# A change to a kernel

A Trainium2 kernel in Tile. Each change is traced through the code before it is run; then its result is given, and at the end why.

## The inputs

From the reference program:

~~~python
D_MODEL = 1024
BATCH = 1
SEQ = 256
DEPTH = 2
CHUNK = 64
Q_BLOCK = 128
EPS = 1e-6
A_HEADS = 8
A_NOPE = 64
A_ROPE = 32
A_VDIM = 64
A_QLORA = 256
A_KVLORA = 128
ROPE_THETA = 10000.0
B_HEADS = 4
B_DIM = 64
POOL_WINDOWS = (2, 4, 8, 16)
POOL_CH = 64
A_WIDTH = A_HEADS * A_VDIM
B_WIDTH = B_HEADS * B_DIM
C_WIDTH = len(POOL_WINDOWS) * POOL_CH
D_MIX = A_WIDTH + B_WIDTH + C_WIDTH
A_IN = A_QLORA + A_KVLORA + A_ROPE
B_IN = 3 * B_WIDTH
D_IN = A_IN + B_IN + C_WIDTH
N_GROUPS = 4
EXPERTS_PER_GROUP = 8
TOP_K_INNER = 2
D_EXPERT = 256
kernel_name = 'hybrid_mla_stickbreak_pool_hmoe'
_drawn_inputs = setup_inputs
def setup_inputs(seed: int = 0) -> dict:
    key = jax.random.key(seed)
    ks = jax.random.split(key, 20)
    L, D = DEPTH, D_MODEL
    def nrm(k, shape, fan_in):
        return jax.random.normal(k, shape, jnp.float32) * (fan_in ** -0.5)
    def gain(k, shape):
        return 1.0 + 0.02 * jax.random.normal(k, shape, jnp.float32)
    return {
        'x': jax.random.normal(ks[0], (BATCH, SEQ, D), jnp.float32),
        'norm1_g': gain(ks[1], (L, D)),
        'w_in': nrm(ks[2], (L, D, D_IN), D),
        'q_norm_g': gain(ks[3], (L, A_QLORA)),
        'w_uq': nrm(ks[4], (L, A_QLORA, A_HEADS * (A_NOPE + A_ROPE)), A_QLORA),
        'kv_norm_g': gain(ks[5], (L, A_KVLORA)),
        'w_ukv': nrm(ks[6], (L, A_KVLORA, A_HEADS * (A_NOPE + A_VDIM)), A_KVLORA),
        'pool_w': nrm(ks[7], (L, len(POOL_WINDOWS), POOL_CH, POOL_CH), POOL_CH),
        'pool_scale': gain(ks[8], (L, C_WIDTH)),
        'w_out': nrm(ks[9], (L, D_MIX, D), D_MIX),
        'norm2_g': gain(ks[10], (L, D)),
        'w_group': nrm(ks[11], (L, D, N_GROUPS), D),
        'b_group': 0.01 * jax.random.normal(ks[12], (L, N_GROUPS), jnp.float32),
        'w_expert': nrm(ks[13], (L, D, N_GROUPS * EXPERTS_PER_GROUP), D),
        'b_expert': 0.01 * jax.random.normal(ks[14], (L, N_GROUPS * EXPERTS_PER_GROUP), jnp.float32),
        'w_gate': nrm(ks[15], (L, N_GROUPS, EXPERTS_PER_GROUP, D, D_EXPERT), D),
        'w_up': nrm(ks[16], (L, N_GROUPS, EXPERTS_PER_GROUP, D, D_EXPERT), D),
        'w_down': nrm(ks[17], (L, N_GROUPS, EXPERTS_PER_GROUP, D_EXPERT, D), D_EXPERT),
        'final_g': gain(ks[18], (D,)),
    }
def setup_inputs(seed=0):
    import zlib
    import numpy as np
    out = dict(_drawn_inputs(seed))
    spreads = {}
    factors = {'q_norm_g': 8.0, 'kv_norm_g': 2.823, 'b_group': 3.026, 'final_g': 8.481, 'b_expert': 3.218}
    for name, (base, spread) in spreads.items():
        noise = np.random.default_rng([zlib.crc32(name.encode()), seed]).standard_normal(out[name].shape)
        drawn = base * np.exp(spread * noise) if base else spread * noise
        out[name] = __import__('jax').numpy.asarray(drawn.astype(out[name].dtype))
    for name, factor in factors.items():
        out[name] = (out[name] * factor).astype(out[name].dtype)
    return out
~~~

## The kernel

This version passes the check below. Parts that the changes do not touch are left out, as marked.

~~~python
from collections import deque
from contextlib import ExitStack
import numpy as np
import concourse.bass as bass
import concourse.tile as tile
from concourse import mybir
F32 = mybir.dt.float32
F32R = mybir.dt.float32r
I32 = mybir.dt.int32
U32 = mybir.dt.uint32
AF = mybir.ActivationFunctionType
OP = mybir.AluOpType
AX = mybir.AxisListType
L, S, D = 2, 256, 1024
NH, NE, CAP = 8, 32, 32
WIN = (2, 4, 8, 16)
EPS = 1e-6
BIG = 1e30
NSLOT = 23
AHEAD = 3
NV = 61
TAIL = 4
SM_UK, SM_UV, SM_PW, SM_RT = 0, 512, 1024, 1280
class Null:
    def __getattr__(self, name):
        return self
    def __call__(self, *args, **kwargs):
        return self
    __getitem__ = __call__
class Ring:
    def __init__(self, nc, pool, plan):
        self.nc, self.pool, self.plan = nc, pool, plan
        self.idle = deque(range(NSLOT))
        self.stream, self.issued, self.now = [], 0, 0
        self.live, self.first, self.spans = {}, {}, {}
    def tile(self, dtype):
        i = self.idle.popleft()
        return i, self.pool.tile([128, 2048], dtype, name=f"slot{i}", tag=f"slot{i}")
    def tick(self):
        self.now += 1
        while self.plan and self.issued < len(self.stream) and self.plan[self.issued] <= self.now:
            name, src, then = self.stream[self.issued]
            self.live[name] = i, t = self.tile(F32)
# ... lines 44 to 54 left out
    def take(self, name, dtype=F32):
        if self.plan:
            self.live[name] = self.tile(dtype)
        self.tick()
        self.first[name] = self.now
        return self.live[name][1] if self.plan else self.pool
    def get(self, name):
        self.tick()
        self.first.setdefault(name, self.now)
        return self.live[name][1] if self.plan else self.pool
    def drop(self, *names):
        for n in names:
            if self.plan:
                self.idle.append(self.live.pop(n)[0])
            self.spans.setdefault(n, []).append((self.first.pop(n), self.now + 1))
        self.tick()
    def rehearsed(self):
        used = np.zeros(self.now + 3, int)
        for v in self.spans.values():
            for a, b in v:
                used[a:b] += 1
# ... lines 76 to 84 left out
def v3(t, a, b, c0=0):
    return t[:, c0:c0 + a * b].rearrange("p (a b) -> p a b", a=a)
class Net:
    def __init__(self, tc, ctx, a, plan):
# ... lines 89 to 91 left out
        big = into(tc.tile_pool(name="big", bufs=1))
        cst = into(tc.tile_pool(name="cst", bufs=1))
        self.sm = into(tc.tile_pool(name="sm", bufs=2))
        psp = into(tc.tile_pool(name="ps", bufs=1, space=bass.MemoryType.PSUM))
        into(tc.manual_schedule())
        self.ps = psp.tile([128, 8, 512], F32, name="ps")
        self.x = big.tile([128, 2, D], F32, name="x")
        self.ss, self.xq = None, {}
        self.ring = r = Ring(nc, big, plan)
        self.feed, self.ready = deque(), deque()
        def load_x(q):
            return lambda: nc.sync.dma_start(self.x[:, :, q * 256:q * 256 + 256], a["x"][q])
        def add(name, src, *then):
            r.stream.append((name, src, then))
        def w(l, k, *idx, then=()):
            for i in idx:
                add(f"{k}{i}.{l}", a[k][l, i], *then)
        def we(l, g, *idx):
            for i in idx:
                add(f"we{g * 12 + i}.{l}", a["we"][(l * 8 + g) * 12 + i])
# ... lines 112 to 135 left out
        c = lambda n, *s, dt=F32: cst.tile([128, *s], dt, name=n)
# ... lines 137 to 150 left out
        g.affine_select(self.lower, self.ones, pattern=[[1, 128]], compare_op=OP.is_gt, fill=0.0,
                        base=0, channel_multiplier=-1)
        nc.vector.tensor_scalar(self.nones, self.ones, -1.0, None, op0=OP.mult)
        nc.vector.tensor_scalar(self.ntri, self.lower, 1.0, None, op0=OP.subtract)
        g.memset(self.tq[0:64, 0], -(96.0 ** -0.5))
# ... lines 156 to 167 left out
    def tables(self):
        q, a = self.nc.sync, self.a
        q.dma_start(self.tk, a["tk"])
        q.dma_start(self.tq[64:128, 0], a["tq"])
        q.dma_start(self.tq[0:64, 1], a["tq"])
        q.dma_start(self.band, a["band"])
    def mm(self, out, lhsT, rhs, start, stop):
        self.nc.tensor.matmul(out, lhsT, rhs, start=start, stop=stop, skip_group_check=True)
    def warm(self, n, bank):
        for _ in range(n):
            self.mm(self.ps[:, bank, 0:128], self.ones, self.ident, True, True)
    def mm3(self, out, a, b, start, stop):
        self.mm(out, a[0], b[0], start, False)
        self.mm(out, a[0], b[1], False, False)
        self.mm(out, a[1], b[0], False, stop)
    def parts(self, hi, lo, in_, scale=None, pool=False):
        V = self.nc.gpsimd if pool else self.nc.vector
        self.ev("v" if pool else "a", hi, in_, scale)
        if scale is None:
            V.tensor_tensor(lo, in_, hi.bitcast(F32), op=OP.subtract)
        else:
            V.scalar_tensor_tensor(lo, in_, scale, hi.bitcast(F32), op0=OP.mult, op1=OP.subtract)
    def weights(self, l):
        add = lambda name, c, n, last, how=0: self.feed.append((f"{name}.{l}", c, n, last, how))
# ... lines 192 to 201 left out
        for c in (6, 7, 4, 5, 0, 1, 2, 3):
            for n in range(2):
                add(f"wo{c // 2}", c % 2 * 1024 + n * 512, 512, c % 2 + n == 2)
        self.wbuf = [v3(self.ring.take(n, F32R), 4, 512) for n in ("wH", "wL")]
        self.turns = 0
    def split(self, ahead=AHEAD):
        while self.feed and len(self.ready) <= ahead:
            name, c, n, last, how = self.feed.popleft()
            piece = self.ring.get(name)[:, c:c + n]
            hl = [b[:, self.turns % 4, 0:n] for b in self.wbuf]
            self.parts(*hl, piece, pool=self.turns % 2 and not how)
            self.turns += 1
            self.ready.append(hl)
            if last:
                self.ring.drop(name)
    def weight(self, ahead=AHEAD):
        self.split(ahead)
        return self.ready.popleft()
    def tr(self, out, in_):
        self.nc.tensor.transpose(out, in_, self.ident)
    def ev(self, eng, out, in_, scale=None):
        nc = self.nc
        if eng == "a":
            nc.scalar.activation(out, in_, AF.Copy, scale=1.0 if scale is None else scale)
        elif scale is None:
            nc.vector.tensor_copy(out, in_)
        else:
            nc.vector.tensor_scalar(out, in_, scale, None, op0=OP.mult)
    def square(self, eng, junk, in_, acc):
        if eng == "a":
            self.nc.scalar.activation(junk, in_, AF.Square, accum_out=acc)
        else:
            self.nc.vector.scalar_tensor_tensor(junk, in_, 1.0, in_, op0=OP.mult, op1=OP.mult, accum_out=acc)
    def squares(self, q, junk, engines="aa"):
        if q == 0:
            self.ss = self.sm.tile([128, 2, 4], F32, name="ss")
        for t in range(2):
            self.square(engines[t], junk[:, t * 256:t * 256 + 256], self.x[:, t, q * 256:q * 256 + 256],
                        self.ss[:, t, q:q + 1])
    def inv_rms(self, name):
        nc = self.nc
        s = self.sm.tile([128, 2], F32, name="s")
        r = self.sm.tile([128, 2], F32, name=name)
        nc.vector.tensor_reduce(s, self.ss, axis=AX.X, op=OP.add)
        nc.vector.tensor_scalar(s, s, 1.0 / D, EPS, op0=OP.mult, op1=OP.add)
        nc.gpsimd.tensor_tensor(r, s, self.half[:, 0:2], op=OP.pow)
        return r
    def arrive(self, l, q):
        if q == 0:
            self.xp = [v3(self.ring.take(n, F32R), 8, 256) for n in ("xH", "xL")]
            self.cw = self.ring.take("cw")
            self.weights(l)
        xH, xL = self.xp
        b = self.ps[:, 3]
        for t in range(2):
            for i in range(2):
                k = 2 * q + i
                self.tr(b[:, i * 256 + t * 128:i * 256 + t * 128 + 128], self.x[:, t, k * 128:k * 128 + 128])
        for i in range(2):
            k = 2 * q + i
            self.parts(xH[:, k], xL[:, k], b[:, i * 256:i * 256 + 256], self.vec[:, l, k:k + 1])
            if k == 0:
                self.split(0)
    def measure(self, l, q):
        self.squares(q, self.cw, "av")
        if q == 3:
            self.r1 = self.inv_rms("r1")
    def scales(self):
        V, r1 = self.nc.vector, self.r1
        self.rb2 = r1[:, :, None].to_broadcast([128, 2, 2])
        self.rr = self.sm.tile([128, 2, 2], F32, name="rr")
        V.tensor_tensor(self.rr, self.rb2, self.rb2, op=OP.mult)
        V.tensor_tensor(self.rr, self.rr, self.widths[:, None, :].to_broadcast([128, 2, 2]), op=OP.mult)
    def project_in(self, l, q, part):
        ps, w, k = self.ps, self.weight(AHEAD - (q == 1 and part == 3)), 2 * q + part % 2
        if part < 2:
            for i, j in ((0, 0), (0, 1), (1, 0)):
                for t in range(2):
                    self.mm(ps[:, 4 + t, 0:416], self.xp[i][:, k, t * 128:t * 128 + 128], w[j], k + i + j == 0,
                            k == 7 and i == 1)
        else:
            for b in range(4):
                self.mm3(ps[:, b // 2, b % 2 * 256:b % 2 * 256 + 256], [p[:, b * 128:b * 128 + 128] for p in w],
                         [x[:, k] for x in self.xp], k == 0 and b % 2 == 0, k == 7)
        if q == 3:
            (self.scales, self.latents, self.rescale, self.heads)[part]()
    def latents(self):
        V, G, ps = self.nc.vector, self.nc.gpsimd, self.ps
        sq, self.s2 = (self.sm.tile([128, 2, 2], F32, name=n) for n in ("sq", "s2"))
        for t in range(2):
            for j, c in enumerate((slice(0, 256), slice(256, 384))):
                self.square("a", self.cw[:, 512 + t * 256:768 + t * 256][:, 0:c.stop - c.start], ps[:, 4 + t, c],
                            sq[:, t, j:j + 1])
        V.tensor_tensor(sq, sq, self.rr, op=OP.mult)
        V.tensor_scalar(sq, sq, EPS, None, op0=OP.add)
        G.tensor_tensor(self.s2, sq, self.half.rearrange("p (a b) -> p a b", a=2), op=OP.pow)
        self.dg, self.tkr = v3(self.cw, 2, 128, 1024), v3(self.cw, 2, 64, 1664)
        for t in range(2):
            V.tensor_scalar(self.dg[:, t], self.ident, self.r1[:, t:t + 1], None, op0=OP.mult)
        V.tensor_tensor(self.tkr, self.tk, self.r1[:, :, None].to_broadcast([128, 2, 64]), op=OP.mult)
    def rescale(self):
        V, ps, cw, s2 = self.nc.vector, self.ps, self.cw, self.s2
        V.tensor_tensor(s2, s2, self.rb2, op=OP.mult)
        for t in range(2):
            self.mm(ps[:, 3, t * 128:t * 128 + 128], self.ones, self.dg[:, t], True, True)
        self.bw = self.ring.take("bw")
        rb = self.rb = v3(self.bw, 2, 256)
        for j, f in enumerate((0.125, 1.0)):
            self.nc.scalar.activation(rb[:, j], ps[:, 3, 0:256], AF.Copy, scale=f)
        self.cn, self.krot = v3(cw, 2, 384), v3(cw, 2, 128, 768)
        kt, p = v3(cw, 2, 64, 1792), ps[:, 4:6]
        for t in range(2):
            for j, c in enumerate((slice(0, 256), slice(256, 384))):
                self.ev("va"[t], self.cn[:, t, c], p[:, t, c], s2[:, t, j:j + 1])
        for o, i, n in ((0, 384, 32), (32, 400, 16), (48, 384, 16)):
            V.tensor_tensor(kt[:, :, o:o + n], p[:, :, i:i + n], self.tkr[:, :, o:o + n], op=OP.mult)
        V.tensor_tensor(self.krot.rearrange("p t (a b) -> p t a b", a=4),
                        kt[:, :, None, 0:32].to_broadcast([128, 2, 4, 32]),
                        kt[:, :, None, 32:64].to_broadcast([128, 2, 4, 32]), op=OP.add)
    def heads(self):
        self.qk = v3(self.bw, 4, 256, 512)
        for b in range(2):
            self.nc.vector.tensor_tensor(self.qk[:, 2 * b:2 * b + 2], v3(self.ps[:, b], 2, 256),
                                         self.rb[:, b:b + 1].to_broadcast([128, 2, 256]), op=OP.mult)
    def mixers(self, l):
        nc, ps, ring, vec = self.nc, self.ps, self.ring, self.vec
        sm, mm, mm3, ev, tr = self.sm, self.mm, self.mm3, self.ev, self.tr
        V, A, G = nc.vector, nc.scalar, nc.gpsimd
        cn, krot, qk, r1 = self.cn, self.krot, self.qk, self.r1
        vt = ring.take("vt")
        va, vu = v3(vt, 2, 512), v3(vt, 2, 512, 1024)
        def values_in(ks):
            for k in ks:
                w = self.weight()
                for t in range(2):
                    mm3(ps[:, 6 + t], [x[:, k, t * 128:t * 128 + 128] for x in self.xp], w, k == 0, k == 7)
        values_in(range(1))
        for t in range(2):
            for j in range(2):
                tr(ps[:, 4, j * 256 + t * 128:j * 256 + t * 128 + 128], cn[:, t, j * 128:j * 128 + 128])
            tr(ps[:, 5, t * 128:t * 128 + 128], cn[:, t, 256:384])
            tr(ps[:, 5, 256 + t * 128:256 + t * 128 + 128], krot[:, t])
        values_in(range(1, 2))
        zb = ps[:, 0:4]
        for j in range(2):
            for k in range(2):
                for h in (2 * j, 2 * j + 1):
                    r = slice(64 * (h % 2), 64 * (h % 2) + 64)
                    mm(zb[:, h, (0, 256)[k]:(256, 384)[k]], qk[r, 2 + j, k * 128:k * 128 + 128],
                       qk[r, j, k * 128:256], k == 0, True)
        ring.drop("cw", "bw")
        sp = v3(ring.take("sp"), 4, 384)
        def earlier(s):
            d = s.rearrange("p (b q) -> p b q", b=3)[:, 0::2]
            G.affine_select(d, d, pattern=[[0, 2], [1, 128]], compare_op=OP.is_gt, fill=0.0, base=0,
                            channel_multiplier=-1)
        cT = ring.take("cT", F32R)
        cq, ck = [v3(cT, 2, 256, i * 768) for i in range(2)], [cT[:, i * 768 + 512:i * 768 + 768] for i in range(2)]
        kT = ring.take("kT")
        kv = v3(kT, 8, 256)
        self.parts(*ck, ps[:, 5, 0:256], vec[:, l, 18:19])
        for j in range(2):
            self.parts(cq[0][:, j], cq[1][:, j], ps[:, 4, j * 256:j * 256 + 256], vec[:, l, 16 + j:17 + j])
        ev("a", kv[64:128, 0::2], ps[64:128, 5, None, 256:512].to_broadcast([64, 4, 256]))
        ev("v", kv[0:64, 1::2], ps[0:64, 5, None, 256:512].to_broadcast([64, 4, 256]))
        for h in (0, 2):
            hs = slice(h, h + 2)
            values_in((2 + h,))
            A.activation(sp[:, hs], zb[:, hs, 0:384], AF.Abs)
            values_in((3 + h,))
            A.activation(sp[:, hs], sp[:, hs], AF.Exp, scale=-1.0)
            values_in((4 + h,) if h else ())
            A.activation(sp[:, hs], sp[:, hs], AF.Ln, bias=1.0)
            for i in (h, h + 1):
                V.scalar_tensor_tensor(sp[:, i], zb[:, i, 0:384], 0.0, sp[:, i], op0=OP.max, op1=OP.add)
                earlier(sp[:, i])
        values_in((7,))
        ring.drop("xH", "xL")
        for t in range(2):
            ev("av"[t], vu[:, t], ps[:, 6 + t], r1[:, t:t + 1])
        w = self.weight()
        for j in range(2):
            b = ps[:, 4 + j]
            for e in range(2):
                c = (2 * j + e) * 128
                mm3(b[:, e * 256:e * 256 + 256], [p[:, c:c + 128] for p in w], ck, True, True)
            ev("a", kv[0:64, 4 * j:4 * j + 4:2], v3(b, 2, 256)[0:64])
            ev("v", kv[64:128, 4 * j + 1:4 * j + 4:2], v3(b, 2, 256)[64:128])
        w = self.weight()
        for t in range(2):
            mm3(ps[:, 6 + t], [p[:, t * 128:t * 128 + 128] for p in ck], w, True, True)
            ev("av"[t], va[:, t], ps[:, 6 + t])
        qT = ring.take("qT")
        qv = v3(qT, 8, 256)
        for j in range(4):
            b, w = ps[:, (4, 5, 6, 7)[j]], [p.rearrange("p (r e c) -> p r e c", r=2, e=2) for p in self.weight()]
            for e in range(2):
                for rc in range(2):
                    mm3(b[:, e * 256:e * 256 + 256], [p[:, rc, e] for p in w], [p[:, rc] for p in cq],
                        rc == 0, rc == 1)
            V.tensor_tensor(qv[:, 2 * j:2 * j + 2], v3(b, 2, 256), self.tq, op=OP.mult)
            if j == 1:
                sH, sL = (v3(ring.take(n, F32R), 4, 384) for n in ("sH", "sL"))
            if j % 2:
                hs = slice(j - 1, j + 1)
                A.activation(sH[:, hs], sp[:, hs], AF.Copy)
                G.tensor_tensor(sL[:, hs], sp[:, hs], sH[:, hs].bitcast(F32), op=OP.subtract)
        ring.drop("cT")
        pw, pt, dT = v3(ring.take("pw"), 5, 384), v3(ring.take("pt"), 2, 384), v3(ring.get("pt"), 2, 256, 768)
        low, sums = sm.tile([128, 8, 2], F32, name="low"), sm.tile([128, 8, 2], F32, name="sums")
        spans = (slice(0, 128), slice(128, 384))
        def scores(h):
            b, s = ps[:, 4 + h % 2], pw[:, h % 4]
            mm(b[:, 0:128], qv[:, h, 0:128], kv[:, h, 0:128], True, True)
            mm(b[:, 128:384], qv[:, h, 128:256], kv[:, h], True, True)
            for j, c in enumerate(spans):
                V.tensor_tensor_reduce(s[:, c], b[:, c], self.mask[:, 128 - 128 * j:256], 1.0, BIG, OP.add, OP.min,
                                       low[:, h, j:j + 1])
        def exps(h):
            s = pw[:, h % 4]
            for j, c in enumerate(spans):
                A.activation(s[:, c], s[:, c], AF.Exp, scale=-1.0, bias=low[:, h, j:j + 1],
                             accum_out=sums[:, h, j:j + 1])
        def normalise(j):
            hs = slice(2 * j, 2 * j + 2)
            V.reciprocal(sums[:, hs], sums[:, hs])
            for h in (2 * j, 2 * j + 1):
                for i, c in enumerate(spans):
                    V.tensor_scalar(pw[:, h % 4, c], pw[:, h % 4, c], sums[:, h, i:i + 1], None, op0=OP.mult)
        def turn(h):
            b = ps[:, (6, 4)[h % 2]]
            for j in range(3):
                tr(b[:, j * 128:j * 128 + 128], pw[:, h % 4, j * 128:j * 128 + 128])
            ev("av"[h % 2], pt[:, h % 2], b[:, 0:384])
        def values(o, h, v, p):
            r = slice(64 * (h % 2), 64 * (h % 2) + 64)
            c = slice(h * 64, h * 64 + 64)
            mm(o[r, 0:256], v[:, 0, c], p[:, 0:256], True, False)
            mm(o[r, 128:256], v[:, 1, c], p[:, 256:384], False, True)
        for h in range(2):
            scores(h)
            exps(h)
        def between(h):
            for p in (sH, sL):
                mm(zb[:, h, 0:384], self.ntri, p[:, h], False, False)
                mm(zb[:, h, 128:256], self.nones, p[:, h, 256:384], False, p is sL)
        for h in (0, 2):
            between(h)
            between(h + 1)
            A.activation(sp[:, h:h + 2], zb[:, h:h + 2, 0:384], AF.Exp)
            for i in (h, h + 1):
                earlier(sp[:, i])
        ring.drop("sH", "sL")
        mixed = [v3(ring.take(n, F32R), 8, 256) for n in ("mH", "mL")]
        mH, mL = mixed
        small = ring.get(f"sm.{l}")
        for wi in range(4):
            o = ps[64 * (wi % 2):64 * (wi % 2) + 64, 6, wi // 2 * 256:wi // 2 * 256 + 256]
            u0, u1 = (vu[:, t, 256 + wi * 64:320 + wi * 64] for t in range(2))
            bd = self.band[:, wi]
            mm(o[:, 0:128], u0, bd[:, 0:128], True, True)
            mm(o[:, 144:256], u1, bd[:, 16:128], True, True)
            mm(o[:, 128:144], u1, bd[:, 144:160], True, False)
            mm(o[:, 128:144], u0, bd[:, 128:144], False, True)
        ev("v", dT, v3(ps[:, 6], 2, 256))
        normalise(0)
        scores(2)
        for j in range(2):
            mm(ps[:, 7, j * 256:j * 256 + 256], small[:, SM_PW + j * 128:SM_PW + j * 128 + 128], dT[:, j], True, True)
        for j in range(2):
            self.parts(mH[:, 6 + j], mL[:, 6 + j], ps[:, 7, j * 256:j * 256 + 256], vec[:, l, 19 + j:20 + j])
        scores(3)
        turn(0)
        exps(2)
        exps(3)
        wr = v3(small, 8, 36, SM_RT)
        V.tensor_tensor(wr, wr, vec[:, l, 8:16, None].to_broadcast([128, 8, 36]), op=OP.mult)
        po = ps[:, 0:4]
        def project(c, w=None, ts=range(2), ns=range(2)):
            for n in ns:
                wn = w[n] if w else self.weight()
                for t in ts:
                    mm3(po[:, 2 * t + n], [m[:, c, t * 128:t * 128 + 128] for m in mixed], wn, c == 6, c == 3)
        project(6)
        normalise(1)
        turn(1)
        project(7)
        for h in range(4):
            values(ps[:, 7, h // 2 * 256:h // 2 * 256 + 256], h, vu, sp[:, h])
        self.parts(mH[:, 4:6], mL[:, 4:6], v3(ps[:, 7], 2, 256))
        ring.drop("sp")
        for j in range(4):
            if j < 2:
                scores(2 * j + 4)
                scores(2 * j + 5)
            for h in (2 * j, 2 * j + 1):
                values(ps[:, 7, 0:256], h, va, pt[:, h % 2])
            self.parts(mH[:, j], mL[:, j], ps[:, 7, 0:256])
            if j < 3:
                turn(2 * j + 2)
                turn(2 * j + 3)
            if j < 2:
                exps(2 * j + 4)
                exps(2 * j + 5)
            if j == 1:
                ring.drop("qT", "kT")
            project((4, 5, 0, 1)[j])
            if j < 2:
                normalise(j + 2)
        ring.drop("pw", "pt", "vt")
        return project
    def route(self, l, project):
        nc, ps, ring, vec, sm = self.nc, self.ps, self.ring, self.vec, self.sm
        V, A, G, mm = nc.vector, nc.scalar, nc.gpsimd, self.mm
        T = lambda n, *s: sm.tile([128, *s], F32, name=n, bufs=1)
        tt = V.tensor_tensor
        ws = [[self.weight() for _ in range(2)] for _ in range(2)]
        hn, xT = ring.take("hn"), ring.take("x2")
        hv, xv = v3(hn, 2, D), v3(xT, 2, D)
        wr = v3(ring.get(f"sm.{l}"), 8, 36, SM_RT)
        s4, r2, lT = T("s4", 2, 2), T("r2", 2), self.lT
        lg, g8, e8 = T("lg", 2, 40), T("g8", 2, 8), T("e8", 2, 8)
        gi, ei = (sm.tile([128, 2, 8], U32, name=n, bufs=1) for n in ("gi", "ei"))
        ne, em, h, sel = T("ne", 2, 4), T("em", 2, 32), T("h", 2, 2, 32), T("sel", 2, 32)
        comb, pos, ns = T("comb", 2, 32), T("pos", 2, 32), T("ns", 2, 32)
        st, po = {}, ps[:, 0:4]
        def land(t, n):
            c = slice(n * 512, n * 512 + 512)
            tt(self.x[:, t, c], self.x[:, t, c], po[:, 2 * t + n], op=OP.add)
        def turn(t, n):
            b = ps[:, 4 + 2 * t + n]
            for i in range(4):
                k = 4 * n + i
                self.tr(b[:, i * 128:i * 128 + 128], self.x[:, t, k * 128:k * 128 + 128])
            self.ev("av"[n], xv[:, t, n * 512:n * 512 + 512], b)
        def gauge(t, n):
            c = slice(n * 512, n * 512 + 512)
            self.square("a", hv[:, t, c], self.x[:, t, c], s4[:, t, n:n + 1])
            if n:
                s, r = s4[:, t, 0:1], r2[:, t:t + 1]
                G.tensor_tensor(s, s, s4[:, t, 1:2], op=OP.add)
                G.tensor_scalar(s, s, 1.0 / D, EPS, op0=OP.mult, op1=OP.add)
                G.tensor_tensor(r, s, self.half[:, 0:1], op=OP.pow)
        def logits(t):
            for k in range(8):
                p = k % 2
                mm(ps[64 * p:64 * p + 36, t, 0:128], wr[:, k], xv[:, t, k * 128:k * 128 + 128], k < 2, k > 5)
            self.ev("a", lT[0:36, t], ps[0:36, t, 0:128])
            self.ev("a", lT[64:100, t], ps[64:100, t, 0:128])
        def by_tokens(t):
            mm(ps[:, 2, t * 64:t * 64 + 40], lT[:, t], self.pair, True, True)
        def group(t):
            V.scalar_tensor_tensor(lg[:, t], ps[:, 2, t * 64:t * 64 + 40], r2[:, t:t + 1], vec[:, l, 21:61],
                                   op0=OP.mult, op1=OP.add)
            V.max(g8[:, t], lg[:, t, 0:8])
            V.max_index(gi[:, t], g8[:, t], lg[:, t, 0:8])
            tt(ne[:, t], self.iota[:, 0:4], gi[:, t, 0:1].to_broadcast([128, 4]), op=OP.not_equal)
        def choose(t):
            V.scalar_tensor_tensor(em[:, t].rearrange("p (g e) -> p g e", g=4),
                                   ne[:, t, :, None].to_broadcast([128, 4, 8]), -BIG,
                                   lg[:, t, 8:40].rearrange("p (g e) -> p g e", g=4), op0=OP.mult, op1=OP.add)
            V.max(e8[:, t], em[:, t])
            V.max_index(ei[:, t], e8[:, t], em[:, t])
            tt(h[:, t], self.iota[:, None, :].to_broadcast([128, 2, 32]),
               ei[:, t, 0:2, None].to_broadcast([128, 2, 32]), op=OP.is_equal)
            G.tensor_tensor(sel[:, t], h[:, t, 0], h[:, t, 1], op=OP.add)
            G.tensor_scalar(ns[:, t], sel[:, t], -1e4, 1e4, op0=OP.mult, op1=OP.add)
        def seat(t):
            for j in range(2):
                mm(ps[:, 3, t * 32:t * 32 + 32], self.lower, h[:, t, j], t + j == 0, j == 1)
            if t == 0:
                mm(ps[:, 3, 32:64], self.ones, sel[:, 0], True, False)
        def settle(t):
            tt(pos[:, t], ns[:, t], ps[:, 3, t * 32:t * 32 + 32], op=OP.add)
            self.place(0, d, t, pos)
        for c in (2, 3):
            project(c, ws[c - 2], (0,))
        land(0, 0)
        gauge(0, 0)
        project(2, ws[0], (1,))
        land(0, 1)
        gauge(0, 1)
        G.tensor_scalar(hv[:, 0], self.x[:, 0], r2[:, 0:1], None, op0=OP.mult)
        turn(0, 0)
        turn(0, 1)
        project(3, ws[1], (1,), (0,))
        land(1, 0)
        logits(0)
        gauge(1, 0)
        project(3, ws[1], (1,), (1,))
        land(1, 1)
        ring.drop("mH", "mL", "wH", "wL")
        by_tokens(0)
        turn(1, 0)
        gauge(1, 1)
        turn(1, 1)
        group(0)
        choose(0)
        logits(1)
        self.ev("a", hv[:, 1], self.x[:, 1], r2[:, 1:2])
        self.warm(2, 7)
        by_tokens(1)
        self.warm(2, 7)
        seat(0)
        self.warm(4, 7)
        d = self.sm.tile([128, 2, 128], F32, name="d")
        wk = ring.take("g0")
        group(1)
        settle(0)
        choose(1)
        self.gather(l, hv, d, wk, 4, (0,), (0,))
        seat(1)
        self.gather(l, hv, d, wk, 4, (0,), (1,))
        settle(1)
        st[0] = [d, *self.gather(l, hv, d, wk, 4, (1,))]
        ring.drop("x2", f"sm.{l}")
        bc = lambda ap, n: ap[:, :, None].to_broadcast([128, 2, n])
        dl, ex, w = T("dl", 2, 5), T("ex", 2, 5), T("w", 2, 4)
        tt(dl[:, :, 0:4], lg[:, :, 0:4], bc(g8[:, :, 0], 4), op=OP.subtract)
        tt(dl[:, :, 4], e8[:, :, 1], e8[:, :, 0], op=OP.subtract)
        A.activation(ex, dl, AF.Exp)
        nc.scalar.preload_act_table_set("silu_and_others")
        V.tensor_reduce(w[:, :, 0], ex[:, :, 0:4], axis=AX.X, op=OP.add)
        V.tensor_scalar(w[:, :, 1], ex[:, :, 4], 1.0, None, op0=OP.add)
        V.reciprocal(w[:, :, 0:2], w[:, :, 0:2])
        tt(w[:, :, 2], w[:, :, 0], w[:, :, 1], op=OP.mult)
        tt(w[:, :, 3], w[:, :, 2], ex[:, :, 4], op=OP.mult)
        for j in range(2):
            tt(h[:, :, j], h[:, :, j], bc(w[:, :, 2 + j], 32), op=OP.mult)
        tt(comb, h[:, :, 0], h[:, :, 1], op=OP.add)
        return hv, comb, pos, sel, st
    def place(self, g, d, t, pos):
        self.nc.vector.tensor_tensor(d[:, t].rearrange("p (e s) -> p e s", e=4),
                                     self.iota[:, None, :].to_broadcast([128, 4, 32]),
                                     pos[:, t, 4 * g:4 * g + 4, None].to_broadcast([128, 4, 32]), op=OP.is_equal)
    def gather(self, l, hv, d, wk, b0, ts=(0, 1), ns=(0, 1)):
        xs = v3(wk, 8, 128)
        for n in ns:
            for k in range(4 * n, 4 * n + 4):
                for t in ts:
                    self.mm(self.ps[:, b0 + n, k % 4 * 128:k % 4 * 128 + 128], hv[:, t, k * 128:k * 128 + 128],
                            d[:, t], t == 0 and (k % 4 == 0 or len(ts) > 1), t == 1)
            if 1 in ts:
                self.nc.vector.tensor_tensor(xs[:, 4 * n:4 * n + 4], v3(self.ps[:, b0 + n], 4, 128),
                                             self.vec[:, l, 8 + 4 * n:12 + 4 * n, None].to_broadcast([128, 4, 128]),
                                             op=OP.mult)
        return xs, wk[:, 1024:2048]
    def experts(self, l, routed):
        nc, ps, ring, vec, sm, mm = self.nc, self.ps, self.ring, self.vec, self.sm, self.mm
        V, A, G = nc.vector, nc.scalar, nc.gpsimd
        hv, comb, pos, sel, st = routed
        tail = {}
        def weigh(g):
            for t in range(2):
                d4 = st[g][0][:, t].rearrange("p (e s) -> p e s", e=4)
                G.tensor_tensor(d4, d4, comb[:, t, 4 * g:4 * g + 4, None].to_broadcast([128, 4, 32]), op=OP.mult)
        def collect(g):
            d = sm.tile([128, 2, 128], F32, name="d")
            for t in range(2):
                self.place(g, d, t, pos)
            st[g] = [d, *self.gather(l, hv, d, ring.take(f"g{g}"), 0)]
            weigh(g)
        def hidden(g):
            xs = st[g][1]
            for hf in range(2):
                w = [v3(ring.get(f"we{g * 12 + hf * 4 + j}.{l}"), 4, 512) for j in range(4)]
                for k in range(4):
                    for j in range(4):
                        mm(ps[32 * j:32 * j + 32, 2], xs[:, hf * 4 + k, 32 * j:32 * j + 32], w[j][:, k],
                           hf == 0 and k == 0, hf == 1 and k == 3)
                for j in range(4):
                    ring.drop(f"we{g * 12 + hf * 4 + j}.{l}")
        def bend(g, dT):
            d, h, ws = st[g][0], st[g][2][:, 0:256], sm.tile([128, 1], F32, name="ws")
            A.activation(h, ps[:, 2, 0:256], AF.Silu)
            for t in range(2):
                self.tr(ps[:, 3, 256 + t * 128:256 + t * 128 + 128], d[:, t])
            V.tensor_reduce(ws, ps[:, 3, 256:512], axis=AX.X, op=OP.add)
            V.scalar_tensor_tensor(h, h, ws, ps[:, 2, 256:512], op0=OP.mult, op1=OP.mult)
            V.tensor_scalar(dT, ps[:, 3, 256:512], 0.0, None, op0=OP.is_gt)
        def turn(g, hT):
            for c in range(2):
                self.tr(ps[:, 3, c * 128:c * 128 + 128], st[g][2][:, c * 128:c * 128 + 128])
            V.tensor_copy(hT, ps[:, 3, 0:256])
        def down(g, q, hT, out):
            w = ring.get(f"we{g * 12 + 8 + q}.{l}").rearrange("p (e c n) -> p e c n", e=4, c=2)
            for c in range(2):
                for j in range(4):
                    mm(out[32 * j:32 * j + 32], hT[:, c * 128 + 32 * j:c * 128 + 32 * j + 32], w[:, j, c],
                       c == 0, c == 1)
        def whole(g, hT, dT):
            ys = st[g][2]
            for q in range(4):
                down(g, q, hT, ps[:, 4 + q // 2, q % 2 * 256:q % 2 * 256 + 256])
                if q % 2:
                    n = q // 2
                    self.ev("av"[n], ys[:, n * 512:n * 512 + 512], ps[:, 4 + n])
            ring.drop(*(f"we{g * 12 + 8 + q}.{l}" for q in range(4)))
            for t in range(2):
                for n in range(2):
                    mm(ps[:, 6 + n], dT[:, t * 128:t * 128 + 128], ys[:, n * 512:n * 512 + 512], True, True)
                    xs = self.x[:, t, n * 512:n * 512 + 512]
                    V.tensor_tensor(xs, xs, ps[:, 6 + n], op=OP.add)
            ring.drop(f"g{g}")
        weigh(0)
        for g in range(8):
            if g == 8 - TAIL:
                th, tw = ring.take("th"), ring.take("tail", F32R)
            hidden(g)
            i = (g - 8 + TAIL) * 512
            hT, dT = (st[g][1][:, j:j + 2].rearrange("p k s -> p (k s)") for j in (0, 2)) if i < 0 else (
                th[:, i // 2:i // 2 + 256], tw[:, i // 2:i // 2 + 256])
            bend(g, dT)
            if g + 1 < 8:
                collect(g + 1)
            turn(g, hT)
            if i < 0:
                whole(g, hT, dT)
            else:
                tail[g] = hT, dT
                ring.drop(f"g{g}")
            if g == 1:
                cm, flag = sm.tile([128, 1], F32, name="cm"), sm.tile([128, 1], I32, name="flag")
# ... lines 725 to 728 left out
            if g == 3:
                self.overflow(l, hv, comb, pos, flag)
        ring.drop("hn")
        nc.scalar.preload_act_table_set("natural_log_exp_and_others")
        parts = v3(tw, 4, 256, 1024)
        for q in range(4):
            o, prev = v3(ps[:, 6], 2, 256), None
            def scatter(g, ys):
                for t in range(2):
                    for p in range(2):
                        mm(o[:, t], tail[g][1][:, t * 128:t * 128 + 128], ys[p], g == 8 - TAIL and t + p == 0,
                           g == 7 and p == 1)
            for i, g in enumerate(range(8 - TAIL, 8)):
                b = ps[:, (2, 7)[i % 2], 0:256]
                down(g, q, tail[g][0], b)
                ring.drop(f"we{g * 12 + 8 + q}.{l}")
                ys = [parts[:, i % 2 * 2 + p] for p in range(2)]
                self.parts(*ys, b)
                if prev:
                    scatter(*prev)
# ... lines 749 to 761 left out
            else:
                self.leave(q)
        ring.drop("th", "tail")
        if l + 1 < L:
            for i in range(4):
                self.project_in(l + 1, 3, i)
    def overflow(self, l, hv, comb, pos, flag):
        nc, ps, ring, mm = self.nc, self.ps, self.ring, self.mm
        V, A, we = nc.vector, nc.scalar, self.a["we"]
        names = ("ohT", "og0", "og1", "od", "om")
        hT, g0, g1, dn, om = (ring.take(n) for n in names)
        if not self.plan:
            return ring.drop(*names)
        hx, cw = v3(hT, 8, 256), v3(om, 2, 32)
        wd = dn.rearrange("p (q c n) -> p q c n", q=4, c=2)
        hd, fT, tmp = v3(om, 2, 256, 64), v3(om, 2, 256, 576), v3(om, 2, 32, 1088)
        count = nc.values_load(flag[0:1, 0:1], min_val=0, max_val=S)
        with self.tc.If(count > CAP):
            V.tensor_scalar(cw, pos, CAP - 0.5, None, op0=OP.is_ge)
            V.tensor_tensor(cw, cw, comb, op=OP.mult)
            for k in range(8):
                for t in range(2):
                    self.tr(ps[:, k % 2, t * 128:t * 128 + 128], hv[:, t, k * 128:k * 128 + 128])
                self.ev("av"[k % 2], hx[:, k], ps[:, k % 2, 0:256], self.vec[:, l, 8 + k:9 + k])
            with self.tc.For_i(0, 96, 12) as e0:
                for j in range(4):
# ... lines 788 to 793 left out
                    for t in range(2):
# ... lines 795 to 798 left out
                        V.scalar_tensor_tensor(hd[:, t], hd[:, t], cw[:, t, j:j + 1], ps[:, t, 256:512],
                                               op0=OP.mult, op1=OP.mult)
                        for c in range(2):
                            self.tr(ps[:, 3, c * 256 + t * 128:c * 256 + t * 128 + 128],
                                    hd[:, t, c * 128:c * 128 + 128])
                    V.tensor_copy(fT, v3(ps[:, 3], 2, 256))
# ... lines 805 to 812 left out
                V.tensor_copy(cw[:, :, 0:28], tmp[:, :, 0:28])
        ring.drop(*names)
    def leave(self, q):
        nc, ps = self.nc, self.ps
        if q == 0:
            self.fb, self.y = self.ring.take("fb"), v3(self.ring.take("y"), 2, D)
            fg = self.ring.get("fg")
            for n in range(2):
                self.mm(ps[:, n], self.ones[0:1, :], fg[0:1, n * 512:n * 512 + 512], True, True)
                nc.scalar.activation(self.fb[:, n * 512:n * 512 + 512], ps[:, n], AF.Copy)
        self.squares(q, self.fb[:, 1024:2048])
        for t in range(2):
            c = slice(q * 256, q * 256 + 256)
            (nc.vector, nc.gpsimd)[t].tensor_tensor(self.y[:, t, c], self.x[:, t, c], self.fb[:, c], op=OP.mult)
    def finish(self):
        nc, y = self.nc, self.y
        r = self.inv_rms("r3")
        for n in range(2):
            for t in range(2):
                c = slice(n * 512, n * 512 + 512)
                self.ev("va"[t], y[:, t, c], y[:, t, c], r[:, t:t + 1])
                (nc.sync, nc.scalar)[t].dma_start(self.a["out"][t, :, c], y[:, t, c])
        self.ring.drop("fg", "fb", "y")
def build(tc, a, plan=None):
    with ExitStack() as ctx:
# ... lines 838 to 855 left out
def layout(x, norm1_g, w_in, q_norm_g, w_uq, kv_norm_g, w_ukv, pool_w, pool_scale, w_out, norm2_g, w_group,
# ... lines 857 to 868 left out
    kv = w_ukv.reshape(L, 128, NH, 128)
    pw = np.zeros((L, 128, 2, 128), np.float32)
    for i in range(4):
        s = slice(64 * (i % 2), 64 * (i % 2) + 64)
        pw[:, s, i // 2, s] = pool_w[:, i]
    rt = np.concatenate([w_group, w_expert], -1).reshape(L, 8, 128, 36).transpose(0, 2, 1, 3)
    o["small"] = np.concatenate([kv[..., :64].reshape(L, 128, 512), kv[..., 64:].reshape(L, 128, 512),
                                 pw.reshape(L, 128, 256), rt.reshape(L, 128, 288)], -1)
    wo = w_out.reshape(L, 4, 2, 128, D).transpose(0, 1, 3, 2, 4)
    o["wo"] = wo.reshape(L, 4, 128, 2048)
# ... lines 879 to 903 left out
def kernel(**inputs):
    import concourse.bacc as bacc
    from concourse.bass_utils import run_bass_kernel_spmd
    arrays = layout(**{k: np.asarray(v) for k, v in inputs.items()})
    nc = bacc.Bacc("TRN2", target_bir_lowering=False, num_devices=1)
    a = {k: nc.dram_tensor("in_" + k, v.shape, F32, kind="ExternalInput").ap() for k, v in arrays.items()}
    a["out"] = nc.dram_tensor("out", (2, 128, D), F32, kind="ExternalOutput").ap()
    with tile.TileContext(nc) as tc:
        build(tc, a, build(Null(), Null()))
    r = run_bass_kernel_spmd(nc, [{"in_" + k: v for k, v in arrays.items()}], core_ids=[0])
    return np.asarray(r.results[0]["out"]).reshape(1, S, D)
~~~

## The check

Each version is built for the chip and then run in the instruction-level simulator with its race detector on. The run must end, and the outputs must be finite and agree with the reference within bounds. A version can fail by a data race, a semaphore race, a deadlock, NaN or inf, wrong values, a read of memory that it has not written, or a refusal by the build. The simulator fills memory that was never written with NaN and refuses most reads of bytes that still belong to an earlier tile. Tile gives a tile its slot at its first write; tiles of one tag take their slots in the order in which the code first writes them, while other ready work may be reordered; a deadlock over slots is found when the kernel is built.

## Change 1, to the kernel above

~~~diff
--- before.py
+++ after.py
@@ -350,7 +350,8 @@
                     mm(zb[:, h, (0, 256)[k]:(256, 384)[k]], qk[r, 2 + j, k * 128:k * 128 + 128],
                        qk[r, j, k * 128:256], k == 0, True)
         ring.drop("cw", "bw")
-        sp = v3(ring.take("sp"), 4, 384)
+        spare = ring.take("sp")
+        sp, dT = v3(spare, 4, 384), v3(spare, 2, 256, 1536)
         def earlier(s):
             d = s.rearrange("p (b q) -> p b q", b=3)[:, 0::2]
             G.affine_select(d, d, pattern=[[0, 2], [1, 128]], compare_op=OP.is_gt, fill=0.0, base=0,
@@ -407,18 +408,18 @@
                 A.activation(sH[:, hs], sp[:, hs], AF.Copy)
                 G.tensor_tensor(sL[:, hs], sp[:, hs], sH[:, hs].bitcast(F32), op=OP.subtract)
         ring.drop("cT")
-        pw, pt, dT = v3(ring.take("pw"), 5, 384), v3(ring.take("pt"), 2, 384), v3(ring.get("pt"), 2, 256, 768)
+        pw = v3(ring.take("pw"), 5, 384)
         low, sums = sm.tile([128, 8, 2], F32, name="low"), sm.tile([128, 8, 2], F32, name="sums")
         spans = (slice(0, 128), slice(128, 384))
         def scores(h):
-            b, s = ps[:, 4 + h % 2], pw[:, h % 4]
+            b, s = ps[:, 4 + h % 2], pw[:, h % 5]
             mm(b[:, 0:128], qv[:, h, 0:128], kv[:, h, 0:128], True, True)
             mm(b[:, 128:384], qv[:, h, 128:256], kv[:, h], True, True)
             for j, c in enumerate(spans):
                 V.tensor_tensor_reduce(s[:, c], b[:, c], self.mask[:, 128 - 128 * j:256], 1.0, BIG, OP.add, OP.min,
                                        low[:, h, j:j + 1])
         def exps(h):
-            s = pw[:, h % 4]
+            s = pw[:, h % 5]
             for j, c in enumerate(spans):
                 A.activation(s[:, c], s[:, c], AF.Exp, scale=-1.0, bias=low[:, h, j:j + 1],
                              accum_out=sums[:, h, j:j + 1])
@@ -427,12 +428,12 @@
             V.reciprocal(sums[:, hs], sums[:, hs])
             for h in (2 * j, 2 * j + 1):
                 for i, c in enumerate(spans):
-                    V.tensor_scalar(pw[:, h % 4, c], pw[:, h % 4, c], sums[:, h, i:i + 1], None, op0=OP.mult)
+                    V.tensor_scalar(pw[:, h % 5, c], pw[:, h % 5, c], sums[:, h, i:i + 1], None, op0=OP.mult)
         def turn(h):
             b = ps[:, (6, 4)[h % 2]]
             for j in range(3):
-                tr(b[:, j * 128:j * 128 + 128], pw[:, h % 4, j * 128:j * 128 + 128])
-            ev("av"[h % 2], pt[:, h % 2], b[:, 0:384])
+                tr(b[:, j * 128:j * 128 + 128], pw[:, h % 5, j * 128:j * 128 + 128])
+            ev("av"[h % 2], pw[:, h % 5], b[:, 0:384])
         def values(o, h, v, p):
             r = slice(64 * (h % 2), 64 * (h % 2) + 64)
             c = slice(h * 64, h * 64 + 64)
@@ -495,8 +496,10 @@
                 scores(2 * j + 4)
                 scores(2 * j + 5)
             for h in (2 * j, 2 * j + 1):
-                values(ps[:, 7, 0:256], h, va, pt[:, h % 2])
+                values(ps[:, 7, 0:256], h, va, pw[:, h % 5])
             self.parts(mH[:, j], mL[:, j], ps[:, 7, 0:256])
+            if j == 3:
+                ring.drop("pw", "vt")
             if j < 3:
                 turn(2 * j + 2)
                 turn(2 * j + 3)
@@ -508,7 +511,6 @@
             project((4, 5, 0, 1)[j])
             if j < 2:
                 normalise(j + 2)
-        ring.drop("pw", "pt", "vt")
         return project
     def route(self, l, project):
         nc, ps, ring, vec, sm = self.nc, self.ps, self.ring, self.vec, self.sm
@@ -516,8 +518,7 @@
         T = lambda n, *s: sm.tile([128, *s], F32, name=n, bufs=1)
         tt = V.tensor_tensor
         ws = [[self.weight() for _ in range(2)] for _ in range(2)]
-        hn, xT = ring.take("hn"), ring.take("x2")
-        hv, xv = v3(hn, 2, D), v3(xT, 2, D)
+        hv = v3(ring.take("hn"), 2, D)
         wr = v3(ring.get(f"sm.{l}"), 8, 36, SM_RT)
         s4, r2, lT = T("s4", 2, 2), T("r2", 2), self.lT
         lg, g8, e8 = T("lg", 2, 40), T("g8", 2, 8), T("e8", 2, 8)
@@ -581,6 +582,7 @@
         project(2, ws[0], (1,))
         land(0, 1)
         gauge(0, 1)
+        xv = v3(ring.take("x2"), 2, D)
         G.tensor_scalar(hv[:, 0], self.x[:, 0], r2[:, 0:1], None, op0=OP.mult)
         turn(0, 0)
         turn(0, 1)
~~~

### Trace

1. The diff, hunk by hunk.
   - `sp` take: the tile is named `spare`. `sp` covers columns 0..1535 and `dT` moves to columns 1536..2047 of the same slot.
   - `pw`: the `pt` take is gone, so no transposed buffer remains.
   - `scores`, `exps`, `normalise`: `h % 4` becomes `h % 5`.
   - `turn`: the eviction now goes to `pw[:, h % 5]`, the place it was transposed from, through bank 6 or 4.
   - `values` operand: `pt[:, h % 2]` becomes `pw[:, h % 5]`.
   - Drops: `pw` and `vt` are dropped at j == 3, before the last `project`; the old drop of `pw, pt, vt` goes.
   - `route`: the `x2` take moves from the top to after `gauge(0, 1)`.

2. Shapes. `v3(spare, 2, 256, 1536)` ends at 1536 + 512 = 2048, which is the slot width. `v3(..., 5, 384)` needs 1920 columns, so index 4 is columns 1536..1919. Both fit.

3. Is `dT` live only while `sp` holds its slot? `ev("v", dT, ...)` writes it after bank 6 holds the pooling sums. The two `mm(ps[:, 7, ...], small..., dT[:, j], ...)` read it. Both come before `ring.drop("sp")`, which follows `project(7)`. `earlier(sp[:, i])` touches only the 384 columns of one head, with i up to 3, so it ends at 1536. No overlap; the write of `dT` precedes the read.

4. Is the in-place `turn` sound by itself? Three transposes read columns 0..383 of the head's slice and write PSUM. `ev` then reads the bank and writes the same slice. The write depends on the bank, hence on all three transposes. The operands are legal: ScalarE and VectorE read PSUM and write SBUF, as before. A single turn closes.

5. Early drop of `pw` and `vt`. At j = 3 the last readers are `values(..., 6, ...)` and `values(..., 7, ...)`, issued just before the drop. `turn`, `exps` and `normalise` are guarded by `j < 3` or `j < 2`, and `project(1)` reads `mixed` and weights only. No later use exists by name. A later tile in that slot depends on releases that Tile generates from all accessors.

6. Late take of `x2`. `xv` is read in `turn` and `logits` of `route`, whose first call is `turn(0, 0)`, after the new line. `ring.drop("x2", ...)` still follows. The closure finds `xv` assigned. Slot pressure falls by `pt` for part of the time. The plan is rehearsed from the same code; part of `rehearsed` and `tick` is left out, and nothing printed shows too few slots.

7. Does a five-deep rotation carry both raw scores and transposed results? Each head now occupies its slice from `scores(h)` until `values(h)`. Slices: heads 0..4 use 0..4, head 5 uses 0, head 6 uses 1, head 7 uses 2.

8. Before the loop, in code order: `scores(0)`, `exps(0)`, `scores(1)`, `exps(1)`, `normalise(0)`, `scores(2)` in slice 2, `scores(3)` in slice 3, `turn(0)` leaving head 0's transposed weights in slice 0, `exps(2)`, `exps(3)`, `normalise(1)`, `turn(1)` leaving head 1's in slice 1. Slice 4 is free. No clash yet.

9. Loop, j = 0. The first lines are `scores(2 * j + 4)` and `scores(2 * j + 5)`, that is heads 4 and 5. Head 4 writes slice 4. Head 5 writes slice 5 % 5 = 0. Only afterwards come `values(ps[:, 7, 0:256], h, va, pw[:, h % 5])` for h = 0 and 1. Is slice 0 already consumed? No: `values` for head 0 is its only consumer and stands after the overwrite. Before the change, `scores(5)` wrote slice 1 of `pw` while the transposed weights sat safely in `pt`. Now `values(0)` reads head 5's raw masked scores. Tracked dependencies keep this code order: the write after `turn(0)`'s eviction, then the read. So it is neither a race nor a stale-tile read; the tile is the same and its bytes are written.

10. Later trips. After `values(1)` of j = 0, `turn(2)` and `turn(3)` fill slices 2 and 3, `exps(4)` and `exps(5)` work on slices 4 and 0, then `normalise(2)`. At j = 1, `scores(6)` writes slice 1, whose head 1 was consumed at j = 0. `scores(7)` writes slice 2 before `values` for head 2 reads it: a second overwrite. `values(3)` reads slice 3 intact. `turn(4)` and `turn(5)` take slices 4 and 0. At j = 2, heads 4 and 5 are read from 4 and 0, and heads 6 and 7 turn in slices 1 and 2; at j = 3 those are read. So heads 0 and 2 are corrupt in each layer, on every schedule.

11. How large are the wrong numbers? `scores` stores `b + self.mask` and reduces with `OP.min` from `BIG` = 1e30; `exps` takes exp(-s + low). Masked places must therefore carry a large positive addend. The line that fills `self.mask` is left out, so its exact constant is not visible; the reduction's `BIG` start is consistent with a fill of that size, without proving it.

12. Consequence with a fill near 1e30. Slice 0 has unnormalised scores with masked entries above the diagonal of both diagonal blocks. `values` multiplies these by `va`, giving about 1e30 in bank 7 for nearly every token. `self.parts` passes that to `mH` and `mL`, `project` spreads it over the columns, and `land` adds it to `self.x`. `gauge` squares `x` into `hv`: 1e60 exceeds fp32, so inf appears in the junk output and in `s4`. `pow` with -0.5 would give 0.

13. Does that inf vanish again? In layer 0 `r2` = 0 could make `hv` and the routing finite. In layer 1, `squares` again overflows, `r1` = 0, and `rr` is built from `r1` squared. `latents` computes `sq * self.rr` with `sq` an overflowed square: inf times 0 is NaN. `s2` then carries NaN into `cn` and onward to the output. With a modest fill the same overwrite would instead give finite wrong values.

14. Weighing. Steps 2 to 6 close. Step 9 is certain on all schedules: `scores(5)` destroys head 0's transposed weights before their only read, and step 10 repeats this for head 2. The visible form depends on the mask constant; with the `BIG` scale suggested by step 11, overflow to inf and then NaN comes first. The forecast is a failure by NaN or inf, with finite wrong values as the alternative.

Verdict before the run: it produces NaN or inf (chance of passing: 2 in 100).

### Result

The version produced NaN or inf.

~~~text
NonfiniteError: dt.float32@x_70_set:[[2048, 128], [1, 512]]_acted has 32768 nonfinite elements, 50%
~~~

## Trying a fix

Step 9, repeated for head 2 in step 10. x_70_set with [[2048, 128], [1, 512]] fits the half row of self.x that gauge's Square reads, likely step 12's overflow; the 32768, or 50%, is not derived. Each odd scores(2 * j + 5) must follow values of head 2 * j.

~~~diff
--- before.py
+++ after.py
@@ -495,8 +495,9 @@
             if j < 2:
                 scores(2 * j + 4)
-                scores(2 * j + 5)
             for h in (2 * j, 2 * j + 1):
                 values(ps[:, 7, 0:256], h, va, pw[:, h % 5])
             self.parts(mH[:, j], mL[:, j], ps[:, 7, 0:256])
+            if j < 2:
+                scores(2 * j + 5)
             if j == 3:
                 ring.drop("pw", "vt")
~~~

Head 5 now enters slice 0 after head 0's values, and head 7 enters slice 2 after head 2's. Heads 4 and 6 find slices 4 and 1 free. Bank 5 stays private to the odd scores, exps still follows, and qT and kT are dropped later. No take, drop or weight call moves, so the slot plan is unchanged. The remaining risk is a second fault behind the exact half count, which the arithmetic leaves open. Chance of passing: 88 in 100.

The patched version passed the check.

The run confirms the order: the odd head's scores may enter their slice once `values` has read it. The patched version was not run on a chip. The patch cures the fault and keeps the whole change. It gives up issuing `scores(2 * j + 5)` ahead of the two `values` calls and `self.parts`. Placing it between the two `values` calls would also satisfy the order. The message's exact half stays unexplained in the try.

## Why change 1 failed

The code settles the rule: a slice of `pw` may be rewritten only after its last reader, and since the change that reader is `values(h)`, no longer `turn(h)`. Before the change `turn` wrote `pt`, so overwriting `pw` was harmless. A chip following the failing order would compute with the same wrong operands.

The trace in hindsight. Step 9 decided it, and step 10 holds for the second pair of heads. Step 12 is not borne out in its spread: "about 1e30 in bank 7 for nearly every token" takes every entry above the diagonal as masked. Such a triangle would spoil 127 of the 128 tokens, but the message counts exactly half, so likely 64 tokens. A mask stepping in blocks of 64 (`CHUNK = 64`) would give this; the fill of `self.mask` is left out, so this stays a guess. The overflow site of step 12, the square in `gauge`, agrees with the message.

Steps 11 to 13 rested on that fill. If the site is `gauge`, the spoiled values are large enough to overflow when squared; the exact constant stays open. Step 13's route to NaN in layer 1 was not seen in a run. The patched version keeps the changes closed in steps 2 to 6. Step 6 has one slip: `turn` in `route` writes `xv` and only `logits` reads it; the order that the step draws from it still holds.

To carry over. When a result is written back in place of a separate buffer, walk each slice of the rotation from its first write to its last read and check that the next head with the same index is issued after that read, not merely that the slice count exceeds the old one.
